# Step base of the short-convolution layer in the semaphore counts shared by ScalarE, VectorE and TensorE

A Trainium2 kernel in raw Bass, reviewed for correctness before it was run.

## The reference

~~~python
import math
import jax, jax.numpy as jnp
from jax import lax
import numpy as np
D_MODEL = 1024
BATCH = 1
SEQ = 256
DEPTH = 2
N_MIXERS = 2
N_GLA_LAYERS = (DEPTH + 1) // 2
N_ATTN_LAYERS = DEPTH // 2
GRID_W = 64
GLA_HEADS = 4
GLA_KEY_DIM = D_MODEL // 2
GLA_VAL_DIM = D_MODEL
GLA_DK = GLA_KEY_DIM // GLA_HEADS
GLA_DV = GLA_VAL_DIM // GLA_HEADS
GLA_GATE_RANK = 16
GLA_GATE_NORMALIZER = 16.0
GLA_CHUNK = 64
GLA_IN_DIM = 2 * GLA_KEY_DIM + 2 * GLA_VAL_DIM + 2 * GLA_GATE_RANK
ATTN_HEAD_DIM = 128
ATTN_Q_HEADS = D_MODEL // ATTN_HEAD_DIM
ATTN_KV_HEADS = 2
ATTN_GROUP = ATTN_Q_HEADS // ATTN_KV_HEADS
ATTN_QKV_DIM = (ATTN_Q_HEADS + 2 * ATTN_KV_HEADS) * ATTN_HEAD_DIM
QUERY_BLOCK = 128
ROPE_THETA = 10000.0
ROPE_PAIRS_PER_AXIS = ATTN_HEAD_DIM // 4
D_FF = 2816
CONV_WIDTH = 3
NORM_EPS = 1e-6
def rmsnorm(x, w):
    xf = x.astype(jnp.float32)
    y = xf * lax.rsqrt(jnp.mean(xf * xf, axis=-1, keepdims=True) + NORM_EPS)
    return (y * w.astype(jnp.float32)).astype(x.dtype)
def gla_chunked(q, k, v, log_a, strict):
    B, H, S, dk = q.shape
    dv = v.shape[-1]
    n = S // GLA_CHUNK
    c = lambda t: t.reshape(B, H, n, GLA_CHUNK, t.shape[-1])
    q, k, v, log_a = c(q), c(k), c(v), c(log_a)
    b = jnp.cumsum(log_a, axis=3)
    b_end = b[:, :, :, -1:, :]
    q_dec = q * jnp.exp(b)
    k_inv = k * jnp.exp(-b)
    mask = jnp.tril(jnp.ones((GLA_CHUNK, GLA_CHUNK), dtype=bool), k=-1 if strict else 0)
    att = jnp.where(mask, jnp.einsum('bhncd,bhnsd->bhncs', q_dec, k_inv), 0.0)
    o_intra = jnp.einsum('bhncs,bhnsv->bhncv', att, v)
    kv_chunk = jnp.einsum('bhncd,bhncv->bhndv', k * jnp.exp(b_end - b), v)
    decay_chunk = jnp.exp(b_end[:, :, :, 0, :])
    def step(state, inp):
        d, kv_c = inp
        return d[..., None] * state + kv_c, state
    _, s_prev = lax.scan(step, jnp.zeros((B, H, dk, dv), jnp.float32),
                         (jnp.moveaxis(decay_chunk, 2, 0), jnp.moveaxis(kv_chunk, 2, 0)))
    s_prev = jnp.moveaxis(s_prev, 0, 2)
    o_inter = jnp.einsum('bhncd,bhndv->bhncv', q_dec, s_prev)
    return (o_intra + o_inter).reshape(B, H, S, dv)
def gla_mixer(h, w_in, w_gate_up_f, b_gate_f, w_gate_up_b, b_gate_b, norm_w, w_out):
    B, S, _ = h.shape
    f32 = jnp.float32
    proj = h @ w_in
    q, k, v, g, r = jnp.split(
        proj, [GLA_KEY_DIM, 2 * GLA_KEY_DIM, 2 * GLA_KEY_DIM + GLA_VAL_DIM,
               2 * GLA_KEY_DIM + 2 * GLA_VAL_DIM], axis=-1)
    r_f, r_b = jnp.split(r, 2, axis=-1)
    def heads(t, d):
        return t.reshape(B, S, GLA_HEADS, d).transpose(0, 2, 1, 3).astype(f32)
    def log_decay(r_dir, w_up, b_up):
        logits = (r_dir @ w_up + b_up).astype(f32)
        return heads(jax.nn.log_sigmoid(logits) / GLA_GATE_NORMALIZER, GLA_DK)
    q = heads(q, GLA_DK) * (GLA_DK ** -0.5)
    k = heads(k, GLA_DK)
    v = heads(v, GLA_DV)
    la_f = log_decay(r_f, w_gate_up_f, b_gate_f)
    la_b = log_decay(r_b, w_gate_up_b, b_gate_b)
    flip = lambda t: jnp.flip(t, axis=2)
    o_f = gla_chunked(q, k, v, la_f, strict=False)
    o_b = flip(gla_chunked(flip(q), flip(k), flip(v), flip(la_b), strict=True))
    o = (o_f + o_b).transpose(0, 2, 1, 3)
    o = rmsnorm(o, norm_w) * jax.nn.silu(g.astype(f32).reshape(B, S, GLA_HEADS, GLA_DV))
    return o.reshape(B, S, GLA_VAL_DIM).astype(h.dtype) @ w_out
def apply_rope(x, cos, sin):
    half = x.shape[-1] // 2
    x1, x2 = x[..., :half], x[..., half:]
    return jnp.concatenate([x1 * cos - x2 * sin, x1 * sin + x2 * cos], axis=-1)
def attn_mixer(h, w_qkv, q_norm, k_norm, w_out, cos, sin):
    B, S, _ = h.shape
    proj = h @ w_qkv
    q, k, v = jnp.split(proj, [ATTN_Q_HEADS * ATTN_HEAD_DIM,
                               (ATTN_Q_HEADS + ATTN_KV_HEADS) * ATTN_HEAD_DIM], axis=-1)
    q = q.reshape(B, S, ATTN_Q_HEADS, ATTN_HEAD_DIM)
    k = k.reshape(B, S, ATTN_KV_HEADS, ATTN_HEAD_DIM)
    v = v.reshape(B, S, ATTN_KV_HEADS, ATTN_HEAD_DIM)
    q = apply_rope(rmsnorm(q, q_norm).astype(jnp.float32), cos, sin).astype(h.dtype)
    k = apply_rope(rmsnorm(k, k_norm).astype(jnp.float32), cos, sin).astype(h.dtype)
    n_blk = S // QUERY_BLOCK
    qb = q.reshape(B, S, ATTN_KV_HEADS, ATTN_GROUP, ATTN_HEAD_DIM).transpose(0, 2, 3, 1, 4)
    qb = qb.reshape(B, ATTN_KV_HEADS, ATTN_GROUP, n_blk, QUERY_BLOCK, ATTN_HEAD_DIM)
    qb = qb.transpose(3, 0, 1, 2, 4, 5)
    k = k.transpose(0, 2, 1, 3)
    v = v.transpose(0, 2, 1, 3)
    scale = ATTN_HEAD_DIM ** -0.5
    def block(q_blk):
        s = jnp.einsum('bkgqd,bksd->bkgqs', q_blk, k).astype(jnp.float32) * scale
        p = jax.nn.softmax(s, axis=-1).astype(v.dtype)
        return jnp.einsum('bkgqs,bksd->bkgqd', p, v)
    o = lax.map(block, qb)
    o = o.transpose(1, 0, 4, 2, 3, 5).reshape(B, S, ATTN_Q_HEADS * ATTN_HEAD_DIM)
    return o @ w_out
def conv_ffn(h, w_up, w_conv, b_conv, w_down):
    u = h @ w_up
    u = lax.conv_general_dilated(
        u, w_conv[:, None, :], window_strides=(1,), padding=[(1, 1)],
        dimension_numbers=('NWC', 'WIO', 'NWC'), feature_group_count=u.shape[-1]) + b_conv
    val, gate = jnp.split(u, 2, axis=-1)
    return (jax.nn.silu(gate) * val) @ w_down
def first_inputs(seed: int = 0) -> dict:
    key = jax.random.key(seed)
    ks = jax.random.split(key, 20)
    nrm = lambda k, shape, s: jax.random.normal(k, shape, jnp.float32) * s
    NG, NA = N_GLA_LAYERS, N_ATTN_LAYERS
    return {
        'x': nrm(ks[0], (BATCH, SEQ, D_MODEL), 1.0),
        'norm_mix': 1.0 + nrm(ks[1], (DEPTH, D_MODEL), 0.01),
        'norm_ffn': 1.0 + nrm(ks[2], (DEPTH, D_MODEL), 0.01),
        'gla_w_in': nrm(ks[3], (NG, D_MODEL, GLA_IN_DIM), D_MODEL ** -0.5),
        'gla_w_gate_up_f': nrm(ks[4], (NG, GLA_GATE_RANK, GLA_KEY_DIM), GLA_GATE_RANK ** -0.5),
        'gla_b_gate_f': nrm(ks[5], (NG, GLA_KEY_DIM), 0.1),
        'gla_w_gate_up_b': nrm(ks[6], (NG, GLA_GATE_RANK, GLA_KEY_DIM), GLA_GATE_RANK ** -0.5),
        'gla_b_gate_b': nrm(ks[7], (NG, GLA_KEY_DIM), 0.1),
        'gla_norm': 1.0 + nrm(ks[8], (NG, GLA_DV), 0.01),
        'gla_w_out': nrm(ks[9], (NG, GLA_VAL_DIM, D_MODEL), GLA_VAL_DIM ** -0.5),
        'attn_w_qkv': nrm(ks[10], (NA, D_MODEL, ATTN_QKV_DIM), D_MODEL ** -0.5),
        'attn_q_norm': 1.0 + nrm(ks[11], (NA, ATTN_HEAD_DIM), 0.01),
        'attn_k_norm': 1.0 + nrm(ks[12], (NA, ATTN_HEAD_DIM), 0.01),
        'attn_w_out': nrm(ks[13], (NA, ATTN_Q_HEADS * ATTN_HEAD_DIM, D_MODEL),
                          (ATTN_Q_HEADS * ATTN_HEAD_DIM) ** -0.5),
        'ffn_w_up': nrm(ks[14], (DEPTH, D_MODEL, 2 * D_FF), D_MODEL ** -0.5),
        'ffn_w_conv': nrm(ks[15], (DEPTH, CONV_WIDTH, 2 * D_FF), CONV_WIDTH ** -0.5),
        'ffn_b_conv': nrm(ks[16], (DEPTH, 2 * D_FF), 0.01),
        'ffn_w_down': nrm(ks[17], (DEPTH, D_FF, D_MODEL), D_FF ** -0.5),
    }
def first_block(x, norm_mix, norm_ffn, gla_w_in, gla_w_gate_up_f, gla_b_gate_f,
              gla_w_gate_up_b, gla_b_gate_b, gla_norm, gla_w_out,
              attn_w_qkv, attn_q_norm, attn_k_norm, attn_w_out,
              ffn_w_up, ffn_w_conv, ffn_b_conv, ffn_w_down):
    S = x.shape[1]
    rows = S // GRID_W
    f32 = jnp.float32
    row_idx = jnp.repeat(jnp.arange(rows, dtype=f32), GRID_W)
    col_idx = jnp.tile(jnp.arange(GRID_W, dtype=f32), rows)
    inv_freq = ROPE_THETA ** (-jnp.arange(ROPE_PAIRS_PER_AXIS, dtype=f32) / ROPE_PAIRS_PER_AXIS)
    ang = jnp.concatenate([row_idx[:, None] * inv_freq, col_idx[:, None] * inv_freq], axis=-1)
    cos = jnp.cos(ang)[None, :, None, :]
    sin = jnp.sin(ang)[None, :, None, :]
    for i in range(DEPTH):
        h = rmsnorm(x, norm_mix[i])
        j = i // N_MIXERS
        if i % N_MIXERS == 0:
            x = x + gla_mixer(h, gla_w_in[j], gla_w_gate_up_f[j], gla_b_gate_f[j],
                              gla_w_gate_up_b[j], gla_b_gate_b[j], gla_norm[j], gla_w_out[j])
        else:
            x = x + attn_mixer(h, attn_w_qkv[j], attn_q_norm[j], attn_k_norm[j],
                               attn_w_out[j], cos, sin)
        x = x + conv_ffn(rmsnorm(x, norm_ffn[i]), ffn_w_up[i], ffn_w_conv[i],
                         ffn_b_conv[i], ffn_w_down[i])
    return x
N_A = (DEPTH + 1) // 2
N_B = DEPTH // 2
WIDTH = 3 * D_MODEL // 2
LRU_HEADS = 12
LRU_BLOCK = WIDTH // LRU_HEADS
CONV_A = 4
CONV_B = 3
LRU_C = 8.0
def rmsnorm_2(x, g):
    xf = x.astype(jnp.float32)
    inv = lax.rsqrt(jnp.mean(xf * xf, axis=-1, keepdims=True) + NORM_EPS)
    return (xf * inv * g.astype(jnp.float32)).astype(x.dtype)
def causal_depthwise_conv(u, w, b=None):
    k_width = w.shape[0]
    s = u.shape[1]
    up = jnp.pad(u, ((0, 0), (k_width - 1, 0), (0, 0)))
    out = up[:, 0:s] * w[0]
    for k in range(1, k_width):
        out = out + up[:, k:k + s] * w[k]
    if b is not None:
        out = out + b
    return out
def rg_lru(u, gate_w, gate_b, lam):
    bsz, s, w = u.shape
    uh = u.reshape(bsz, s, LRU_HEADS, LRU_BLOCK)
    g = jnp.einsum('bshi,hio->bsho', uh, gate_w) + gate_b
    g = jax.nn.sigmoid(g.astype(jnp.float32))
    r = g[..., :LRU_BLOCK].reshape(bsz, s, w)
    i = g[..., LRU_BLOCK:].reshape(bsz, s, w)
    log_a = -LRU_C * r * jax.nn.softplus(-lam.astype(jnp.float32))
    a = jnp.exp(log_a)
    mult = jnp.sqrt(-jnp.expm1(2.0 * log_a))
    bterm = mult * (i * u.astype(jnp.float32))
    def combine(left, right):
        a_l, b_l = left
        a_r, b_r = right
        return a_l * a_r, a_r * b_l + b_r
    _, h = lax.associative_scan(combine, (a, bterm), axis=1)
    return h.astype(u.dtype)
def recurrent_mixer(h, w_in, conv_w, conv_b, gate_w, gate_b, lam, w_out):
    u = jnp.einsum('bsd,dc->bsc', h, w_in)
    gate, xb = u[..., :WIDTH], u[..., WIDTH:]
    xb = causal_depthwise_conv(xb, conv_w, conv_b)
    y = rg_lru(xb, gate_w, gate_b, lam)
    return jnp.einsum('bsc,cd->bsd', y * jax.nn.silu(gate), w_out)
def shortconv_mixer(h, w_in, conv_w, w_out):
    u = jnp.einsum('bsd,dc->bsc', h, w_in)
    bg = u[..., :WIDTH]
    cg = u[..., WIDTH:2 * WIDTH]
    xv = u[..., 2 * WIDTH:3 * WIDTH]
    gate = u[..., 3 * WIDTH:]
    y = bg * causal_depthwise_conv(cg * xv, conv_w)
    return jnp.einsum('bsc,cd->bsd', y * jax.nn.silu(gate), w_out)
def second_inputs(seed: int = 0) -> dict:
    key = jax.random.key(seed)
    ks = jax.random.split(key, 16)
    f32 = jnp.float32
    x = jax.random.normal(ks[0], (BATCH, SEQ, D_MODEL), f32)
    norm_g = 1.0 + 0.02 * jax.random.normal(ks[1], (DEPTH, D_MODEL), f32)
    a_w_in = jax.random.normal(ks[2], (N_A, D_MODEL, 2 * WIDTH), f32) * D_MODEL ** -0.5
    a_conv_w = jax.random.normal(ks[3], (N_A, CONV_A, WIDTH), f32) * CONV_A ** -0.5
    a_conv_b = 0.02 * jax.random.normal(ks[4], (N_A, WIDTH), f32)
    a_gate_w = jax.random.normal(ks[5], (N_A, LRU_HEADS, LRU_BLOCK, 2 * LRU_BLOCK), f32) * LRU_BLOCK ** -0.5
    a_gate_b = 0.02 * jax.random.normal(ks[6], (N_A, LRU_HEADS, 2 * LRU_BLOCK), f32)
    a0 = jax.random.uniform(ks[7], (N_A, WIDTH), f32, minval=0.9, maxval=0.999)
    a_lambda = jnp.log(a0) - jnp.log1p(-a0)
    a_w_out = jax.random.normal(ks[8], (N_A, WIDTH, D_MODEL), f32) * WIDTH ** -0.5
    b_w_in = jax.random.normal(ks[9], (N_B, D_MODEL, 4 * WIDTH), f32) * D_MODEL ** -0.5
    b_conv_w = jax.random.normal(ks[10], (N_B, CONV_B, WIDTH), f32) * CONV_B ** -0.5
    b_w_out = jax.random.normal(ks[11], (N_B, WIDTH, D_MODEL), f32) * WIDTH ** -0.5
    final_g = 1.0 + 0.02 * jax.random.normal(ks[12], (D_MODEL,), f32)
    return {"x": x, "norm_g": norm_g, "a_w_in": a_w_in, "a_conv_w": a_conv_w,
            "a_conv_b": a_conv_b, "a_gate_w": a_gate_w, "a_gate_b": a_gate_b,
            "a_lambda": a_lambda, "a_w_out": a_w_out, "b_w_in": b_w_in,
            "b_conv_w": b_conv_w, "b_w_out": b_w_out, "final_g": final_g}
def second_block(x, norm_g, a_w_in, a_conv_w, a_conv_b, a_gate_w, a_gate_b, a_lambda,
              a_w_out, b_w_in, b_conv_w, b_w_out, final_g):
    for i in range(DEPTH):
        h = rmsnorm_2(x, norm_g[i])
        j = i // N_MIXERS
        if i % N_MIXERS == 0:
            x = x + recurrent_mixer(h, a_w_in[j], a_conv_w[j], a_conv_b[j], a_gate_w[j],
                                    a_gate_b[j], a_lambda[j], a_w_out[j])
        else:
            x = x + shortconv_mixer(h, b_w_in[j], b_conv_w[j], b_w_out[j])
    return rmsnorm_2(x, final_g)
def setup_inputs(seed=0):
    out = dict(first_inputs(seed))
    for name, value in second_inputs(seed + 1).items():
        if name != "x":
            out[name + "_2"] = value
    return out
def reference(
    x, norm_mix, norm_ffn, gla_w_in, gla_w_gate_up_f, gla_b_gate_f, gla_w_gate_up_b,
    gla_b_gate_b, gla_norm, gla_w_out, attn_w_qkv, attn_q_norm, attn_k_norm, attn_w_out,
    ffn_w_up, ffn_w_conv, ffn_b_conv, ffn_w_down, norm_g_2, a_w_in_2, a_conv_w_2, a_conv_b_2,
    a_gate_w_2, a_gate_b_2, a_lambda_2, a_w_out_2, b_w_in_2, b_conv_w_2, b_w_out_2, final_g_2,
):
    x = first_block(
        x, norm_mix, norm_ffn, gla_w_in, gla_w_gate_up_f, gla_b_gate_f, gla_w_gate_up_b,
        gla_b_gate_b, gla_norm, gla_w_out, attn_w_qkv, attn_q_norm, attn_k_norm, attn_w_out,
        ffn_w_up, ffn_w_conv, ffn_b_conv, ffn_w_down,
    )
    return second_block(
        x, norm_g_2, a_w_in_2, a_conv_w_2, a_conv_b_2, a_gate_w_2, a_gate_b_2, a_lambda_2,
        a_w_out_2, b_w_in_2, b_conv_w_2, b_w_out_2, final_g_2,
    )
_drawn_inputs = setup_inputs
def setup_inputs(seed=0):
    import zlib
    import numpy as np
    out = dict(_drawn_inputs(seed))
    spreads = {}
    factors = {'norm_mix': 3.498,
     'norm_ffn': 4.679,
     'gla_norm': 7.648,
     'attn_q_norm': 8.0,
     'attn_k_norm': 8.0,
     'ffn_b_conv': 4.774,
     'norm_g_2': 3.184,
     'a_conv_b_2': 9.587,
     'a_gate_b_2': 33.029,
     'final_g_2': 8.026}
    for name, (base, spread) in spreads.items():
        noise = np.random.default_rng([zlib.crc32(name.encode()), seed]).standard_normal(out[name].shape)
        drawn = base * np.exp(spread * noise) if base else spread * noise
        out[name] = __import__('jax').numpy.asarray(drawn.astype(out[name].dtype))
    for name, factor in factors.items():
        out[name] = (out[name] * factor).astype(out[name].dtype)
    return out
~~~

## The kernel before

This version deadlocked:

~~~text
DeadlockException: Deadlock detected!
simulate(): machine quiescent with 9 timeline(s) still parked — deadlock:
  core 0 I-1559: parked on SemWait { wait: SyncWait { sync_type: semaphore, id: 146, ant_name: Some("act_ready"), wait_mode: sem_ge_imm, wait_value: Some(30), wait_reg: None }, receive_overhead_ns: 4 }
  core 0 I-3195: parked on SemWait { wait: SyncWait { sync_type: semaphore, id: 147, ant_name: Some("a_hi_ready"), wait_mode: sem_ge_imm, wait_value: Some(30), wait_reg: None }, receive_overhead_ns: 7 }
  core 0 I-3197: parked on DeviceAcquire { device: Engine { engine: DVE, component: WAIT_STAGE }, role: OTHER, parts: DeviceParts { mask: 65535, mode: 0 } }
  core 0 I-3199: parked on DeviceAcquire { device: Engine { engine: DVE, component: WAIT_STAGE }, role: OTHER, parts: DeviceParts { mask: 65535, mode: 0 } }
  core 0 I-396: parked on SemWait { wait: SyncWait { sync_type: semaphore, id: 122, ant_name: Some("sumsq"), wait_mode: sem_ge_imm, wait_value: Some(27), wait_reg: None }, receive_overhead_ns: 35 }
  core 0 I-398: parked on DeviceAcquire { device: Engine { engine: Pool, component: WAIT_STAGE }, role: OTHER, parts: DeviceParts { mask: 65535, mode: 0 } }
  core 0 I-7266: parked on SemWait { wait: SyncWait { sync_type: semaphore, id: 148, ant_name: Some("a_lo_ready"), wait_mode: sem_ge_imm, wait_value: Some(30), wait_reg: None }, receive_overhead_ns: 12 }
[cut]
~~~

Parts that the change does not touch are left out, as marked.

~~~python
import math
from contextlib import ExitStack
import numpy as np
import concourse.bass as bass
from concourse import mybir
P = 128
D = 1024
S = 256
T = S // P
KC = D // P
EPS = 1e-6
GLA_HEADS, GLA_DK, GLA_DV, GLA_RANK, CHUNK = 4, 128, 256, 16, 64
GLA_KEYS = GLA_HEADS * GLA_DK
GATE_NORM = 16.0
Q_HEADS, KV_HEADS, HD = 8, 2, 128
GROUP = Q_HEADS // KV_HEADS
D_FF = 2816
WIDTH = 1536
LRU_HEADS = WIDTH // P
LRU_C = 8.0
UNIT = 2048
RAW = 3
RING = 6
FFN_ITERS = D_FF // 256
LRU_ITERS = LRU_HEADS // 2
SC_ITERS = WIDTH // P
U_Q, U_K, U_V, U_G, U_GO = 0, 2, 4, 8, 12
U_FFN = [16, 59]
FFN_UNITS = 3 * FFN_ITERS
U_KV = U_FFN[0] + FFN_UNITS
U_AQ, U_AO = U_KV + 2, U_KV + 6
assert U_AO + 4 == U_FFN[1]
U_LRU = U_FFN[1] + FFN_UNITS
U_SC = U_LRU + 3 * LRU_ITERS
UNITS = U_SC + 3 * SC_ITERS
def sc_half(u):
    n = u - U_SC
    return n == 3 * SC_ITERS - 1 or (n >= 2 and (n - 2) % 3 == 2)
NORMS = ["mix0", "turn", "ffn0", "mix1", "ffn1", "lru", "sc"]
C_GAMMA = {n: KC * i for i, n in enumerate(NORMS)}
C_FFN = [KC * len(NORMS) + i * 8 * D_FF // P for i in range(2)]
C_GB = C_FFN[1] + 8 * D_FF // P
C_LCONV = C_GB + 2 * GLA_HEADS
C_LGB = C_LCONV + 5 * LRU_HEADS
C_LAM = C_LGB + 2 * LRU_HEADS
C_SCONV = C_LAM + LRU_HEADS
N_PAR = C_SCONV + 3 * SC_ITERS
R_FINAL, R_QN, R_KN = 0, D, D + HD
N_ROW = R_KN + HD
def generations():
    g, f, first, full = 0, 0, {}, {}
    stages = [("rank", 1, 1), ("q", 2, 0), ("k", 2, 0), ("z", 0, 4),
              ("att", 2 * GLA_HEADS, 2 * GLA_HEADS), ("o", 0, 2 * T), ("ffn0", 0, 0),
              ("kv", 2, 1), ("kT", 0, 0), ("qT", 0, 0), ("ffn1", 0, 0),
              ("lru", 0, 2 * LRU_ITERS), ("sc", 0, 0)]
    for name, banks, signals in stages:
        first[name], full[name] = g, f + 1
        g, f = g + banks, f + signals
    return first, full
GEN, FULL = generations()
def lru_plan():
    units, u = {}, U_LRU
    order = [("x", 0), ("g", 0), ("x", 1)]
    for j in range(1, LRU_ITERS + 2):
        order += [("x", j + 1), ("g", j), ("d", j - 2)]
    for kind, e in order:
        if 0 <= e < LRU_ITERS:
            units[kind, e] = u
            u += 1
    assert u == U_SC
    return units
def up_unit(base, e, k):
    return base + k if e == 0 else base + 3 * e - 1 + k
def ffn_unit(base, e, k):
    return up_unit(base, e, k) - (e == FFN_ITERS - 1)
MOVED = {base + FFN_UNITS - 5 + n: base + FFN_UNITS - 5 + m for base in U_FFN for n, m in ((0, 1), (1, 2), (2, 0))}
LRU_UNIT = lru_plan()
BRANCH_BANK, GATE_BANK, HEAD_BANKS = 0, 2, (1, 3)
SCORE_BANKS = [GEN["kv"] % 4, (GEN["kv"] + 1) % 4]
TURNED_BANKS = [(GEN["kv"] + 2) % 4, (GEN["kv"] + 3) % 4]
PAIRS = Q_HEADS // 2
STEPS = T * PAIRS
LRU_AHEAD = [([5], [6], []), ([7], [8], []), ([9], [10], []), ([11], [12], [13]), ([14], [15], [16]),
             ([17], [18], [19])]
LRU_AHEAD = [[[U_LRU + u for u in units] for units in step] for step in LRU_AHEAD]
FREED = {"ffn0": 1, "mix1": 2, "ao": 3, "ffn1": 4, "lru": 5, "sc": 6, "final": 7}
LAYERS = ["ffn0", "mix1", "ffn1", "lru", "sc", "final"]
NTH = {n: i for i, n in enumerate(NORMS)}
HALVES = 2 * T
FRONT = {n: i + 2 * (i > 0) for i, n in enumerate(NORMS)}
HI = {n: (1 + KC) * i - (KC if i else 0) for i, n in enumerate(NORMS)}
LO = KC
WARM = 29
N_CONSTS = 2
COPIES = 3
RANKS = COPIES * 2 * GLA_RANK
STEP_FFN = [0, FFN_ITERS]
STEP_LRU = 2 * FFN_ITERS
STEP_SC = STEP_LRU + LRU_ITERS + 1
SUM_FFN = [0, 2 * FFN_ITERS - 1]
SUM_SC = 2 * (2 * FFN_ITERS - 1)
RMS = {"mix0": 0, "gla": 2, "k": 4, "q": 5}
ROOTS = ["ffn0", "mix1", "ffn1", "lru", "sc", "final"]
SUMS = {"mix0": 0, "gla": 4, "ffn0": 6, "mix1": 10, "ffn1": 14, "lru": 18, "sc": 22, "final": 26}
class Chain:
    def __init__(self, eng, sem):
        self.eng, self.sem, self.n, self.per, self.i = eng, sem, 0, 0, 0
    def mark(self, ins):
        ins.then_inc(self.sem, 1)
        self.n += 1
    def wait(self):
        self.eng.wait_ge(self.sem, self.n + self.per * self.i)
    def enter(self, per, i):
        self.per, self.i, self.start = per, i, self.n
    def leave(self, trips):
        assert self.n - self.start == self.per, (self.n - self.start, self.per)
        self.n, self.per, self.i = self.start + self.per * trips, 0, 0
def two_block_kernel(nc, x_in, stream, par_in, row_in, wr_in, gup_in, gatew_in, rope_in, out):
    f32, f32r, u32 = mybir.dt.float32, mybir.dt.float32r, mybir.dt.uint32
    ALU, ACT, AX = mybir.AluOpType, mybir.ActivationFunctionType, mybir.AxisListType
    ctx = ExitStack()
    with ctx:
        def sem(name):
            return ctx.enter_context(nc.semaphore(name))
        top = (nc.sbuf_base + 63) // 64 * 64
        def put(name, shape, dt=f32, at=None):
            nonlocal top
            offset = top if at is None else at
            if at is None:
                top += (4 * int(np.prod(shape[1:])) + 63) // 64 * 64
            return nc.alloc_sbuf_tensor_at(name, shape, dt, offset=offset)
        raw = put("raw", [P, RAW, UNIT])
        w_hi = put("w_hi", [P, RING, UNIT], f32r)
        w_lo = put("w_lo", [P, RING, UNIT], f32r)
        x = put("x", [P, T, D])
        hh = put("hh", [P, KC, 2, S], f32r)
        h_hi, h_lo = hh[:, :, 0, :], hh[:, :, 1, :]
        par = put("par", [P, N_PAR])
        row = put("row", [P, N_ROW])
        wr = put("wr", [P, KC, 2 * GLA_RANK])
        gup = put("gup", [RANKS, 2, GLA_KEYS], f32r)
        rope = put("rope", [P, T, 2, HD])
        ident = put("ident", [P, P])
        causal = put("causal", [P, T, P])
        chunk_on = put("chunk_on", [P, S])
        power = put("power", [P, 20])
        rt = put("rt", [RANKS, S], f32r)
        half_mean = put("half_mean", [P, T])
        root = put("root", [P, (T + 1) * len(ROOTS)])
        stat, mean, rstd = (put(n, [P, 20]) for n in ("stat", "mean", "rstd"))
        sp4, sp8, lam_e, lam_s, lam_q, lam_p = (put(n, [P, LRU_HEADS]) for n in ("sp4", "sp8", "lam_e", "lam_s", "lam_q", "lam_p"))
        xn_at = top
        xn = put("xn", [P, T, D])
        a_hi = put("a_hi", [P, 2, 2, S], f32r)
        a_lo = put("a_lo", [P, 2, 2, S], f32r)
        stage_at = top
        gatew_at = nc.sbuf_usable_end // 64 * 64 - 4 * LRU_HEADS * 2 * P
        gatew = put("gatew", [P, LRU_HEADS, 2 * P], at=gatew_at)
        def stage(at, end, *buffers):
            made = []
            for name, shape in buffers:
                made.append(put(name, shape, at=at))
                at += (4 * int(np.prod(shape[1:])) + 31) // 32 * 32
            assert at <= end, (buffers[0][0], at - end)
            return made
        sbuf_end = nc.sbuf_usable_end
        v, qT, kT, la = stage(stage_at, sbuf_end, ("v", [P, T, D]), ("qT", [P, GLA_HEADS, S]),
                              ("kT", [P, GLA_HEADS, S]), ("la", [P, 2, GLA_HEADS, S]))
        wr_hi = put("wr_hi", [P, KC, RANKS], f32r, at=stage_at)
        wr_lo = put("wr_lo", [P, KC, RANKS], f32r, at=stage_at + 4 * KC * RANKS)
        gup_raw = put("gup_raw", [RANKS, 2, GLA_KEYS], at=stage_at + 4 * (T * D + 2 * GLA_HEADS * S))
        lt, = stage(xn_at, stage_at, ("lt", [P, 2, GLA_HEADS, S]))
        ep, en, ed, dd, qd, ki, kd, qt, kt = stage(
            xn_at, stage_at, *((n, [P, 2, S]) for n in ("ep", "en", "ed", "dd", "qd", "ki", "kd")),
            ("qt", [P, 2, P]), ("kt", [P, 2, P]))
        sg = put("sg", [P, T, D], at=xn_at + 4 * T * D)
        cacc, sgl, actf, usum = stage(stage_at, gatew_at, ("cacc", [P, 2, 2, S]), ("sgl", [P, 2, S]), ("actf", [P, 2, S]),
                                      ("usum", [P, 2, 2, S]))
        qT2, qr, kv, kr, kT2, nb, sm, mx, early = stage(
            stage_at, sbuf_end, ("qT2", [P, Q_HEADS, S]), ("qr", [P, T, D]), ("kv", [P, T, 2 * KV_HEADS * HD]),
            ("kr", [P, T, KV_HEADS * HD]), ("kT2", [P, KV_HEADS, S]),
            ("nb", [P, 2, 2]), ("sm", [P, 2, 2]), ("mx", [P, 2, 2]), ("early", [P, 1]))
        tabs, rtmp = stage(xn_at + 8 * D, stage_at, ("tabs", [P, 2, 2, T, HD]), ("rtmp", [P, D]))
        sq = put("sq", [P, D], at=xn_at)
        pt = put("pt", [P, 2, 2, S], at=xn_at)
        kn = put("kn", [P, T, KV_HEADS * HD], at=xn_at + 4 * D + 2 * D)
        pm = put("pm", [P, 2, 2, S], at=xn_at + 4 * D)
        xc, gg, rg, ig, ug, iu = stage(stage_at, gatew_at, *((n, [P, 2, S]) for n in ("xc", "gg", "rg", "ig", "ug", "iu")))
        xb, sgate, su, aa = stage(xn_at, xn_at + 4 * T * D, *((n, [P, 2, S]) for n in ("xb", "sgate", "su", "aa")))
        yy, actl = ig, iu
        pp, ct, sgs, ys, acts = stage(stage_at, gatew_at, *((n, [P, S]) for n in ("pp", "ct", "sgs", "ys", "acts")))
        ring = ctx.enter_context(nc.psum_tensor("ring", [P, 4, 512], f32))
        acc = ctx.enter_context(nc.psum_tensor("acc", [P, T, D], f32))
        x_loaded = [sem(f"x_loaded{t}") for t in range(T)]
        consts_loaded, gatew_loaded = sem("consts_loaded"), sem("gatew_loaded")
        rows_loaded = sem("rows_loaded")
        bank_done = sem("bank_done")
        half_added = sem("half_added")
        gup_loaded, gup_hi_ready, gup_ready = (sem(n) for n in ("gup_loaded", "gup_hi_ready", "gup_ready"))
        wr_hi_ready, wr_lo_ready = sem("wr_hi_ready"), sem("wr_lo_ready")
        raw_loaded = [sem(f"raw_loaded{s}") for s in range(RAW)]
        hi_split = sem("hi_split")
        lo_split = sem("lo_split")
        used = sem("used")
        filled = sem("filled")
        ring_free = sem("ring_free")
        acc_free = [sem(f"acc_free{t}") for t in range(T)]
        sumsq = sem("sumsq")
        head_sumsq = sem("head_sumsq")
        rms_ready = sem("rms_ready")
        half_ready, root_ready = sem("half_ready"), sem("root_ready")
        xn_ready = sem("xn_ready")
        x_turned = sem("x_turned")
        h_front = sem("h_front")
        h_hi_ready = sem("h_hi_ready")
        h_lo_ready = sem("h_lo_ready")
        heads_hi_ready = sem("heads_hi_ready")
        made = sem("made")
        tables_ready = sem("tables_ready")
        z_read = sem("z_read")
        z_abs, soft_ready, scan_ready = sem("z_abs"), sem("soft_ready"), sem("scan_ready")
        dd_ready, exps_ready, prod_ready = sem("dd_ready"), sem("exps_ready"), sem("prod_ready")
        v_ready, sg_ready = sem("v_ready"), sem("sg_ready")
        taps_ready = sem("taps_ready")
        gate_ready = sem("gate_ready")
        act_ready = sem("act_ready")
        a_hi_ready, a_lo_ready = sem("a_hi_ready"), sem("a_lo_ready")
        q_tile = sem("q_tile")
        q_read = sem("q_read")
        sq_ready, roped = sem("sq_ready"), sem("roped")
        k_turned, kT_taken, q_turned, qT_taken = (sem(n) for n in ("k_turned", "kT_taken", "q_turned", "qT_taken"))
        qT_front = sem("qT_front")
        nb_ready, exp_ready = sem("nb_ready"), sem("exp_ready")
        scores_ready = sem("scores_ready")
        probs_ready = sem("probs_ready")
        probs_turned = sem("probs_turned")
        pt_ready = sem("pt_ready")
        o_ready, o_free = sem("o_ready"), sem("o_free")
        lam_ready, sp4_ready = sem("lam_ready"), sem("sp4_ready")
        ri_ready, tanh_ready, decay_ready, sqrt_ready = (sem(n) for n in ("ri_ready", "tanh_ready", "decay_ready", "sqrt_ready"))
        cross_ready, summed = sem("cross_ready"), sem("summed")
        ffn_conv = sem("ffn_conv")
        pp_ready = sem("pp_ready")
        branch_free = sem("branch_free")
        conv_ready = sem("conv_ready")
        gate_free = sem("gate_free")
        branch_crossed, gate_crossed, gate_summed = sem("branch_crossed"), sem("gate_crossed"), sem("gate_summed")
        branch_used = sem("branch_used")
        out_ready, out_stored = sem("out_ready"), sem("out_stored")
        act_own, dve_own, pool_own = sem("act_own"), sem("dve_own"), sem("pool_own")
        def turned_at(name, t, kc, n=1):
            if (name, t) == ("turn", 1):
                return ring[:, kc // 4, kc % 4 * P:(kc % 4 + n) * P]
            return acc[:, 1 if name == "turn" else t, kc * P:(kc + n) * P]
        def o_of(t, h):
            return ring[:, 2 * t + h // 2, h % 2 * GLA_DV:(h % 2 + 1) * GLA_DV]
        def copies(a):
            return a[:, :, :].rearrange("p k (c n) -> p k c n", c=COPIES)
        def z_of(d, h):
            return acc[:, d, h * S:(h + 1) * S]
        def squared(t):
            return sq if t == 0 else qr[:, 0, :]
        def heads_of(n):
            if n < PAIRS:
                where = acc[:, 0, n % 2 * 512:n % 2 * 512 + S]
            else:
                where = ring[:, TURNED_BANKS[n % 2], 0:S]
            return where.rearrange("p (k s) -> p k s", k=2)
        block = ctx.enter_context(nc.Block())
        @block.sync
        def _(sp):
            def load(u, i=0, half=False):
                n = UNIT // 2 if half else UNIT
                src = stream[bass.ds(MOVED.get(u, u) + 3 * i, 1), :, 0:n].rearrange("o p n -> (o p) n")
                sp.dma_start(raw[:, u % RAW, 0:n], src).then_inc(raw_loaded[u % RAW], 16)
            for t in range(T):
                sp.dma_start(x[:, t, :], x_in[0, t * P:(t + 1) * P, :]).then_inc(x_loaded[t], 16)
            sp.dma_start(par[:, :], par_in).then_inc(consts_loaded, 16)
            sp.dma_start(wr[:, :, :], wr_in.rearrange("p (c n) -> p c n", c=KC)).then_inc(consts_loaded, 16)
            for u in range(RAW):
                load(u)
            for c in range(COPIES):
                sp.dma_start(gup_raw[c * 2 * GLA_RANK:(c + 1) * 2 * GLA_RANK, :, :],
                             gup_in.rearrange("r (a n) -> r a n", a=2)).then_inc(gup_loaded, 16)
            def loads(first, end):
                whole = (end - first) // RAW
                with sp.Fori(0, whole) as i:
                    for k in range(RAW):
                        sp.wait_ge(lo_split, RAW * i + first + k - RAW + 1)
                        load(first + k, i)
                for u in range(first + RAW * whole, end):
                    sp.wait_ge(lo_split, u - RAW + 1)
                    load(u)
            first = RAW
            for base in U_FFN:
                end = base + FFN_UNITS - 5
                loads(first, end)
                for u in range(end, end + RAW):
                    sp.wait_ge(lo_split, u - RAW + 1)
# ... lines 300 to 378 left out
        def _(act):
# ... lines 380 to 493 left out
            def ffn(n):
                B, C, J, M = U_FFN[n], C_FFN[n], STEP_FFN[n], SUM_FFN[n]
# ... lines 496 to 679 left out
            def act_high(e):
                act.wait_ge(act_ready, STEP_LRU + e + 1)
                act.wait_ge(used, LRU_UNIT["d", e - 2] + 1 if e >= 2 else U_LRU)
                nc.scalar.activation(a_hi[:, e % 2, :, :], actl[:, :, :], ACT.Copy).then_inc(a_hi_ready, 1)
            for j in range(LRU_ITERS):
                e, plan = j - 1, LRU_AHEAD[j]
                branch_taken(j)
# ... lines 687 to 703 left out
                for u in plan[2]:
                    split(u)
            e = LRU_ITERS - 1
            gates(e)
            tanhs(e)
# ... lines 709 to 716 left out
            def sc_step(e, i=0, splits=3, first=False):
# ... lines 718 to 732 left out
                nc.scalar.activation(sgs[:, :], gate, ACT.Silu).then_inc(gate_ready, 1)
                act.wait_ge(act_ready, STEP_SC + e + 1 + 2 * i)
                act.wait_ge(used, U_SC + 3 * e - 1 + 6 * i)
                nc.scalar.activation(a_hi[:, e % 2, 0, :], acts[:, :], ACT.Copy).then_inc(a_hi_ready, 1)
# ... lines 737 to 750 left out
        def _(dve):
# ... lines 752 to 926 left out
            def products(h):
# ... lines 928 to 931 left out
                C = CHUNK
# ... lines 933 to 996 left out
            def ffn(n):
                B, C, J, M = U_FFN[n], C_FFN[n], STEP_FFN[n], SUM_FFN[n]
# ... lines 999 to 1075 left out
            NK = T * KV_HEADS
# ... lines 1077 to 1188 left out
            def inputs_gated(e):
# ... lines 1190 to 1192 left out
                if e:
                    dve.wait_ge(a_lo_ready, STEP_LRU + e)
                nc.vector.tensor_tensor(iu[:, :, :], ig[:, :, :], xc[:, :, :], ALU.mult).then_inc(branch_used, 1)
            def lru_conv(j):
                if j == 0:
                    dve.wait_ge(branch_crossed, 1)
                    nc.vector.tensor_tensor(xb[:, :, :], ring[:, 0:2, 0:S], xb[:, :, :], ALU.add).then_inc(branch_free, 1)
                    dve.wait_ge(branch_free, 1)
                dve.wait_ge(taps_ready, 2 * STEP_LRU + j + 1)
                for back in (1, 2, 3):
                    for k in range(2):
# ... lines 1204 to 1221 left out
            def recurrence(e):
# ... lines 1223 to 1228 left out
                own.wait()
                if e == LRU_ITERS - 1:
                    lru_gate(e)
                dve.wait_ge(gate_free, e + 1)
                nc.vector.tensor_tensor(actl[:, :, :], yy[:, :, :], gg[:, :, :], ALU.mult).then_inc(act_ready, 1)
            def lru_gate(j):
# ... lines 1235 to 1239 left out
                else:
                    dve.wait_ge(act_ready, STEP_LRU + j)
                    gate = two(GATE_BANK)
                dve.wait_ge(gate_ready, STEP_LRU + j + 1)
                nc.vector.tensor_tensor(gg[:, :, :], gate, sgate[:, :, :], ALU.mult).then_inc(gate_free, 1)
            def act_low(e):
                dve.wait_ge(a_hi_ready, STEP_LRU + e + 1)
                nc.vector.tensor_tensor(a_lo[:, e % 2, :, :], actl[:, :, :], a_hi[:, e % 2, :, :].bitcast(f32),
                                        ALU.subtract).then_inc(a_lo_ready, 1)
            for j in range(LRU_ITERS):
                e, plan = j - 1, LRU_AHEAD[j]
                if j:
# ... lines 1252 to 1265 left out
                for u in plan[2]:
                    split(u)
            e = LRU_ITERS - 1
            inputs_gated(e)
            recurrence(e)
            act_low(e)
            early_boundary(5, U_SC, "sc")
            def sc_step(e, i=0, splits=3):
# ... lines 1274 to 1277 left out
                if splits:
                    split(U_SC + 4 + 3 * e, i, half=sc_half(U_SC + 4 + 3 * e))
                dve.wait_ge(taps_ready, 2 * STEP_LRU + LRU_ITERS + e + 1 + 2 * i)
                own.mark(nc.vector.scalar_tensor_tensor(out=ct[:, 1:S], in0=pp[:, 0:S - 1], scalar=par[:, bass.ds(c + 1, 1)],
                                                        in1=ct[:, 1:S], op0=ALU.mult, op1=ALU.add))
# ... lines 1283 to 1289 left out
                else:
                    dve.wait_ge(gate_ready, STEP_SC + e)
                    branch = ring[:, 2, 0:S]
                own.wait()
                own.mark(nc.vector.tensor_tensor(ys[:, :], branch, ct[:, :], ALU.mult))
                dve.wait_ge(gate_ready, STEP_SC + e + 2 * i)
                own.wait()
                nc.vector.tensor_tensor(acts[:, :], ys[:, :], sgs[:, :], ALU.mult).then_inc(act_ready, 1)
                if splits:
                    split(U_SC + 5 + 3 * e, i, half=sc_half(U_SC + 5 + 3 * e))
                dve.wait_ge(a_hi_ready, STEP_SC + e + 1 + 2 * i)
                nc.vector.tensor_tensor(a_lo[:, e % 2, 0, :], acts[:, :], a_hi[:, e % 2, 0, :].bitcast(f32),
                                        ALU.subtract).then_inc(a_lo_ready, 1)
# ... lines 1303 to 1321 left out
        def _(pe):
            PARTS = ((0, 0), (0, 1), (1, 0))
# ... lines 1324 to 1477 left out
            def scores(h):
# ... lines 1479 to 1481 left out
                C = CHUNK
# ... lines 1483 to 1528 left out
            def ffn(n, after):
                B, J, M = U_FFN[n], STEP_FFN[n], SUM_FFN[n]
# ... lines 1531 to 1731 left out
            def lru_down(e, tiles=range(T), halves=(0, 1)):
                pe.wait_ge(a_lo_ready, STEP_LRU + e + 1)
                end = e == LRU_ITERS - 1
                tall(LRU_UNIT["d", e], lambda a, kc, t: a_parts[a][:, e % 2, kc, t * P:(t + 1) * P], (0, 1), first=e == 0, end=end,
                     layer_ends=end, tiles=tiles, halves=halves)
            for j in range(LRU_ITERS):
                if j + 1 < LRU_ITERS:
                    wide(LRU_UNIT["x", j + 1], BRANCH_BANK, free=(branch_free, j + 1))
                gates(j)
                if j:
                    wide(LRU_UNIT["g", j], GATE_BANK, free=(gate_free, j))
                if j >= 2:
                    lru_down(j - 2)
            e = LRU_ITERS - 1
            lru_down(e - 1, tiles=(0,))
            lru_down(e, tiles=(0,))
# ... lines 1748 to 1757 left out
            def sc_down(e, u, i=0, end=False):
                pe.wait_ge(a_lo_ready, STEP_SC + e + 1 + 2 * i)
                tall(u, lambda a, kc, t: a_parts[a][:, e % 2, 0, t * P:(t + 1) * P], (0,), (e, i) == (0, 0), end, i, layer_ends=end)
            first_pair("sc", U_SC)
# ... lines 1762 to 1778 left out
def weight_stream(w):
# ... lines 1780 to 1803 left out
    lru = {}
    for e in range(LRU_ITERS):
        lru[LRU_UNIT["g", e]] = wide_unit(lru_in, list(range(256 * e, 256 * (e + 1))))
        lru[LRU_UNIT["x", e]] = wide_unit(lru_in, list(range(WIDTH + 256 * e, WIDTH + 256 * (e + 1))))
# ... lines 1808 to 1818 left out
def channel_parameters(w):
    cols = [tiles(w["norm_mix"][0]), np.tile(tiles(w["gla_norm"][0]), (1, GLA_HEADS)), tiles(w["norm_ffn"][0]), tiles(w["norm_mix"][1]), tiles(w["norm_ffn"][1]),
# ... lines 1821 to 1840 left out
def kernel(**inputs):
# ... lines 1842 to 1860 left out
    for name, a in arrays.items():
        a = np.ascontiguousarray(a)
        sent[f"in_{name}_dram"] = a
        args.append(nc.dram_tensor(f"in_{name}_dram", a.shape, mybir.dt.from_np(a.dtype), kind="ExternalInput").ap())
    out = nc.dram_tensor("out_dram", (1, S, D), mybir.dt.float32, kind="ExternalOutput").ap()
# ... lines 1866 to 1869 left out
~~~

## The change

The short-convolution layer takes its semaphore targets from `STEP_SC`, the number of activation steps completed before it starts. The two FFN layers contribute `FFN_ITERS` steps each and the LRU layer contributes `LRU_ITERS`, so the base becomes `STEP_LRU + LRU_ITERS`. With that base, the first short-convolution step waits for the 29th activation, high part and low part. All three engines can then leave the point where the previous version stopped.

~~~diff
--- before.py
+++ after.py
@@ -95,9 +95,9 @@
 COPIES = 3
 RANKS = COPIES * 2 * GLA_RANK
 STEP_FFN = [0, FFN_ITERS]
 STEP_LRU = 2 * FFN_ITERS
-STEP_SC = STEP_LRU + LRU_ITERS + 1
+STEP_SC = STEP_LRU + LRU_ITERS
 SUM_FFN = [0, 2 * FFN_ITERS - 1]
 SUM_SC = 2 * (2 * FFN_ITERS - 1)
 RMS = {"mix0": 0, "gla": 2, "k": 4, "q": 5}
 ROOTS = ["ffn0", "mix1", "ffn1", "lru", "sc", "final"]
~~~

## The check

The check is the build for the chip, then a run in the instruction-level simulator with its race detector on. The run must end, and the outputs must be finite and agree with the reference within bounds. The ways it can end:

A. it passes
B. a data race: two accesses to the same memory (SBUF, PSUM or DRAM) that nothing orders, a PSUM bank conflict among them
C. a semaphore race: a wait that different increments can meet, or an increment or clear that is not ordered with a wait and can change what the wait sees
D. deadlock or hang: instructions wait on each other for ever, whether the build finds the cycle, the simulator stops, or the run times out
E. NaN or inf turns up in an output or on the way
F. wrong values: finite, but they differ from the reference by more than the check allows
G. a read of memory that was never written or still holds another tile's data, or an access out of bounds
H. the build refuses the kernel: no space, an operand or instruction that the hardware rules do not allow, or a check of the builder such as low-precision accumulation
I. the chip stops the program with an error

## The review, before the run

**Values.** `FFN_ITERS` is 11 and `LRU_ITERS` is 6, so `STEP_LRU` is 22. `STEP_SC` falls from 29 to 28. Every wait built on `STEP_SC` drops by one, so each such semaphore needs its own count.

**`act_ready`.**
- In the LRU layer, `act_high(5)` waits for 22+5+1 = 28, so at least 28 increments precede the short convolution.
- The old run parked ScalarE at 30, while VectorE had passed its `acts` multiply and sat at `a_hi_ready` 30. One short-convolution increment therefore did not reach 30, so the prior count is exactly 28.
- The new wait `STEP_SC + e + 1 + 2 * i` gives 29 at e=0, which is the increment of that step's `acts`. This is right.

**`a_hi_ready` and `a_lo_ready`.**
- `act_low(5)` and `lru_down(5)` wait for 28, one increment per LRU step.
- The new waits of 29 at e=0 match the first short-convolution writes. The old deadlock is gone.

**Buffer reuse.**
- `a_hi[:, e % 2, 0, :]` is guarded by `act.wait_ge(used, U_SC + 3 * e - 1 + 6 * i)`, which does not depend on `STEP_SC`.
- VectorE cannot overwrite `acts` early, because it waits for the same step's `a_hi_ready` before leaving the step.
- ScalarE cannot overwrite `sgs` in step e+1 before VectorE has read step e, because it waits for `act_ready` of step e first.

**`gate_ready`, the doubtful one.**
- ScalarE increments it after `nc.scalar.activation(sgs[:, :], gate, ACT.Silu)`.
- In the LRU layer, `lru_gate(j)` waits for `STEP_LRU + j + 1`. With j=5 that is 28, so at least 28 increments precede the short convolution.
- The Silu of short-convolution step e (with i=0) is therefore at the earliest increment 29+e.
- VectorE waits `dve.wait_ge(gate_ready, STEP_SC + e + 2 * i)` right before multiplying `ys` by `sgs`. This form has no `+ 1`, unlike the other three semaphores.
- With the old base of 29 it asked for 29+e, the correct Silu. With 28 it asks for 28+e, which the last LRU gate already meets at e=0. At later steps the previous step's Silu meets it.
- The loop term `2 * i` advances by the two steps of a trip, so the shortfall of one persists through every trip.

**Is the Silu ordered by anything else?**
- `taps_ready` and the early `split(U_SC + 4 + 3 * e, ...)` come before the multiply on VectorE, so what they wait for must be finished earlier.
- After its Silu, ScalarE's next action is the wait for this step's `act_ready`, with nothing between. Any tap or high part that VectorE needs before the multiply must therefore precede the Silu in ScalarE's program, and cannot order it.
- `own.wait()` covers VectorE's own results only.
- No remaining wait on VectorE names this Silu, so the read of `sgs` for `acts` and ScalarE's write of `sgs` are unordered.

**PSUM.** The branch path `dve.wait_ge(gate_ready, STEP_SC + e)` before `branch = ring[:, 2, 0:S]` is short by one in the same way. That wait seems to keep VectorE's read away from ScalarE's read of the gate. The Trainium skill's PSUM page says reads by these two engines on one bank and quadrant collide. The gate's bank is not in the shown code, so the `sgs` conflict is the firmer case.

**Other risks.** A weaker wait adds no deadlock. Shapes, dtypes, layouts and space do not change. The bytes of `sgs` hold data from earlier stages, so a NaN from unwritten memory is unlikely. A stale gate would also corrupt values, but the race detector should stop the run first. `gate_ready` is raised in the shown code by ScalarE alone, so a semaphore race is unlikely.

**Least trust:** the two `gate_ready` waits in VectorE's `sc_step`. They relied on the extra one in the old base.

A 6%, B 86%, C 2%, D 2%, E 0.5%, F 2%, G 0.5%, H 0.5%, I 0.5%.

Forecast: B

## The result

The version failed with a data race.

~~~text
RaceCondition: Single-core race (core 0)
READ(sgs_128) without proper synchronization with prior op WRITE(sgs_128) which is Activation instruction #574, but this READ is only synchronized with Activation instructions through #573.
Prior Instruction I-1557 : ACT Activation wait:S[summed]>=44 out=[dt.float32@sgs_128_set:[[256, 128], [1, 256]]] in=[dt.float32@usum_100_set+768:[[1024, 128], [1, 256]], 0, 1, 0] func=ActivationFunctionType.Silu  update:S[gate_ready]++1
Current Instruction I-3191 : DVE TensorTensor wait:S[dve_own]>=319 out=[dt.float32@acts_130_set:[[256, 128], [1, 256]]] in=[dt.float32@ys_129_set:[[256, 128], [1, 256]], dt.float32@sgs_128_set:[[256, 128], [1, 256]]] op=AluOpType.mult  update:S[act_ready]++1
~~~

## The repair

A later version passed the same check. Against the failing version:

~~~diff
--- before.py
+++ after.py
@@ -1282,23 +1282,23 @@
                                                         in1=ct[:, 1:S], op0=ALU.mult, op1=ALU.add))
                 own.wait()
                 own.mark(nc.vector.scalar_tensor_tensor(out=ct[:, 2:S], in0=pp[:, 0:S - 2], scalar=par[:, bass.ds(c, 1)],
                                                         in1=ct[:, 2:S], op0=ALU.mult, op1=ALU.add))
                 if splits:
                     summing(SUM_SC + 2 * e + 2 + 4 * i, 1)
                     dve.wait_ge(summed, SUM_SC + 2 * e + 2 + 4 * i)
                     branch = usum[:, 1, 0, :]
                 else:
-                    dve.wait_ge(gate_ready, STEP_SC + e)
+                    dve.wait_ge(gate_ready, STEP_SC + e + 1)
                     branch = ring[:, 2, 0:S]
                 own.wait()
                 own.mark(nc.vector.tensor_tensor(ys[:, :], branch, ct[:, :], ALU.mult))
-                dve.wait_ge(gate_ready, STEP_SC + e + 2 * i)
+                dve.wait_ge(gate_ready, STEP_SC + e + 1 + 2 * i)
                 own.wait()
                 nc.vector.tensor_tensor(acts[:, :], ys[:, :], sgs[:, :], ALU.mult).then_inc(act_ready, 1)
                 if splits:
                     split(U_SC + 5 + 3 * e, i, half=sc_half(U_SC + 5 + 3 * e))
                 dve.wait_ge(a_hi_ready, STEP_SC + e + 1 + 2 * i)
                 nc.vector.tensor_tensor(a_lo[:, e % 2, 0, :], acts[:, :], a_hi[:, e % 2, 0, :].bitcast(f32),
                                         ALU.subtract).then_inc(a_lo_ready, 1)
                 if splits == 3:
                     split(U_SC + 6 + 3 * e, i, half=sc_half(U_SC + 6 + 3 * e))
~~~

## Which parts matter

Each of these was run through the same check:

- only the part of the repair at lines 1291 to 1291 (from `dve.wait_ge(gate_ready, STEP_SC + e)`) of the failing version: failed with a data race, as before
- only the part of the repair at lines 1295 to 1295 (from `dve.wait_ge(gate_ready, STEP_SC + e + 2 * i)`) of the failing version: failed with a data race ("PsumBankConflict: PSUM bank conflict (core 0): DVE READ(ring) and the earlier PE WRITE(ring) both use PSUM bank 2, partitions 0-31, and nothing orders them: the earlier instruction is PE instruction #4745 and engine DVE is only synchronized with PE instructions through #4697. Two engines may not access one 2048-byte PSUM bank within the same 32-partition quadrant at the same time, reads included and whether or not their bytes overlap (here partitions 0-127 on PE and 0-127 on DVE): the bank is one single-ported RAM per partition and the hardware does not ")

## Why

**The fault.** `STEP_SC = STEP_LRU + LRU_ITERS` lowered the base from 29 to 28 for every semaphore that uses it. For `act_ready`, `a_hi_ready` and `a_lo_ready` this was the needed correction. Their waits carry `+ 1`, so at e=0 they now ask for 29, the first short-convolution increment.

Two waits on `gate_ready` in VectorE's `sc_step` have no `+ 1`:

- `dve.wait_ge(gate_ready, STEP_SC + e)` before `branch = ring[:, 2, 0:S]`
- `dve.wait_ge(gate_ready, STEP_SC + e + 2 * i)` before the multiply that reads `sgs`

At i=0, with base 29 they asked for increment 29+e. With base 28 they ask for 28+e, which the last LRU gate already satisfies at e=0.

**How the message comes about.** The prior instruction is ScalarE's Silu into `sgs`, which raises `gate_ready`. The reader is VectorE's multiply of `ys` by `sgs` into `acts`.

The Silu waits for `summed` 44. `SUM_SC` is 42, and VectorE's own target `SUM_SC + 2 * e + 2 + 4 * i` gives 44 at e=0, i=0. If ScalarE uses the same target (its line is left out), this is the first short-convolution step.

The old deadlock agrees. Only a constant changed between the versions. In the old run I-1559 was parked on `act_ready` 30 and I-3195 on `a_hi_ready` 30, and 29+0+1 is 30. I-1557 and I-3191 stand just before them.

So in the first step VectorE waits for `gate_ready` 28 while the Silu supplies 29. The `S[dve_own]>=319` printed on the multiply orders only VectorE's own work. Its ordering against ScalarE ends at #573, one short of the Silu at #574.

**The repair.** Both lines gain `+ 1`, so at i=0 they again ask for 29+e, with `STEP_SC` kept at 28. The later version passes, so the lowered base is right for the other three semaphores.

The results also fix the count. A wait for 28 does not cover the first Silu and a wait for 29 does, so that Silu is increment 29. This is a cure: VectorE now waits for the instruction that produces its operand.

**Which lines matter.** Both do.

- With only line 1291 repaired, the data race remains, because the `sgs` wait is still one short.
- With only line 1295 repaired, a PSUM bank conflict appears on bank 2, between VectorE's read of `ring` and an earlier TensorE write.

Line 1291 therefore orders VectorE's read against TensorE's work, although ScalarE raises the semaphore. In the path without splits no wait on `summed` is shown, and this `gate_ready` wait is what puts the read after TensorE's write. The ordering must run through ScalarE: its Silu follows the matmuls, and VectorE follows the Silu. One count too few leaves VectorE ordered only through TensorE #4697, while the write is #4745.

**Not settled.** The code that chooses `gate` on ScalarE and the call without splits are left out, so which trip reaches the bank conflict is not counted here. The runs do not say whether TensorE's write #4745 covers the bytes VectorE reads. Nor do they show which signal brought VectorE's knowledge of ScalarE up to #573.

## On a chip

Yes, it could do harm. The Trainium skill's overview page says engines run independently and synchronise only through semaphores, so VectorE could multiply by an old or half-written `sgs`; its PSUM page says two engines on one bank and quadrant at once raise a collision error and can return wrong data. Whether the timing on a chip would expose either overlap is not run.

## The review in hindsight

The forecast was right, and so was the named pair: ScalarE's Silu into `sgs` and VectorE's multiply. The deciding step was to count each semaphore separately and to see that the `gate_ready` wait "has no `+ 1`, unlike the other three semaphores". It then checked that no other wait on VectorE could order the Silu.

One gap lies in the PSUM paragraph. It says of the other wait, "That wait seems to keep VectorE's read away from ScalarE's read of the gate." The run with only line 1295 repaired shows a conflict with a TensorE write to bank 2, which the paragraph does not name.

The code printed before the review hinted at this: `ring` is PSUM, which TensorE fills, and the path without splits has `dve.wait_ge(gate_ready, STEP_SC + e)` right before it takes `ring[:, 2, 0:S]`. The path with splits, which waits for `summed` before it sets `branch`, is printed only in the repair. The runs show that the `gate_ready` wait is also what orders TensorE's write before the read, passed on through ScalarE.

## What to carry to other kernels

When a shared count base changes to cure a deadlock, recompute every wait that uses it, one semaphore at a time. A wait written without the `+ 1` its neighbours have may have been right only because of the old base. For each such wait, list everything it orders, including work of a third engine passed on through the signalling one. Here one wait guarded an SBUF operand and the other a PSUM bank written by TensorE, and repairing either alone still failed.
